# A change to a kernel

A Trainium2 kernel in Tile for eight cores. Each change is traced through the code before it is run; then its result is given, and at the end why.

## The inputs

From the reference program:

~~~python
D_MODEL = 1024
BATCH = 1
SEQ = 512
DEPTH = 2
CHUNK = 64
MIX_WIDTH = D_MODEL
SSM_WIDTH = MIX_WIDTH // 2
SSM_GROUP_CH = 16
SSM_GROUPS = SSM_WIDTH // SSM_GROUP_CH
SSM_STATE = 64
DT_MIN = 1e-3
DT_MAX = 1e-1
ATTN_WIDTH = MIX_WIDTH - SSM_WIDTH
HEAD_DIM = 64
N_HEADS = ATTN_WIDTH // HEAD_DIM
Q_BLOCK = 128
IN_WIDTH = SSM_WIDTH + 3 * ATTN_WIDTH + N_HEADS
PEER_HEADS = 8
PEER_N_KEYS = 128
PEER_EXPERTS = PEER_N_KEYS * PEER_N_KEYS
PEER_TOPK = 16
PEER_QUERY_DIM = 128
PEER_HALF = PEER_QUERY_DIM // 2
PEER_BLOCK = 128
RMS_EPS = 1e-6
kernel_name = "hybrid_s5_fox_peer_trunk"
~~~

The reference program's inputs, by name, type and shape, before any split over the cores:

~~~text
x: bfloat16 [1, 512, 1024]
norm1_g: bfloat16 [2, 1024]
w_in: bfloat16 [2, 1024, 2056]
ssm_lambda_re: bfloat16 [2, 32, 64]
ssm_lambda_im: bfloat16 [2, 32, 64]
ssm_log_dt: bfloat16 [2, 32]
ssm_b_re: bfloat16 [2, 32, 64, 16]
ssm_b_im: bfloat16 [2, 32, 64, 16]
ssm_c_re: bfloat16 [2, 32, 16, 64]
ssm_c_im: bfloat16 [2, 32, 16, 64]
ssm_d: bfloat16 [2, 32, 16]
ssm_w_glu: bfloat16 [2, 512, 512]
ssm_b_glu: bfloat16 [2, 512]
fox_b_f: bfloat16 [2, 8]
g_ssm_out: bfloat16 [2, 512]
g_attn_out: bfloat16 [2, 512]
w_o: bfloat16 [2, 1024, 1024]
norm2_g: bfloat16 [2, 1024]
peer_w_q: bfloat16 [2, 1024, 1024]
peer_keys: bfloat16 [2, 8, 2, 128, 64]
peer_u: bfloat16 [2, 16384, 1024]
peer_v: bfloat16 [2, 16384, 1024]
norm_f: bfloat16 [1024]
~~~

## The kernel

This version passes the check below. Parts that the changes do not touch are left out, as marked.

~~~python
import math
import concourse.bass as bass
from concourse import mybir
F32 = mybir.dt.float32
BF = mybir.dt.bfloat16
U32 = mybir.dt.uint32
ALU = mybir.AluOpType
ACTF = mybir.ActivationFunctionType
AX = mybir.AxisListType
RG = [list(range(8))]
EPS = 1e-6
NEG = -1e30
# ... lines 13 to 29 left out
def kernel(tc, ins, outs):
# ... lines 31 to 33 left out
    clk = dict(PE=0.0, ACT=0.0, DVE=0.0, POOL=0.0, SP=0.0, DMA=0.0)
    W, R, EV = {}, {}, {}
# ... lines 36 to 41 left out
    def free(ap):
        n = 1
        for d in ap.shape[1:]:
            n *= d
        return n
    def note(eng, outs, inns, cost, lat=0.12):
        t = clk[eng]
# ... lines 49 to 58 left out
        clk[eng] = t
# ... lines 60 to 65 left out
    class Eng:
        def __init__(self, e, name):
            self.e, self.n = e, name
        def __getattr__(self, op):
# ... lines 70 to 72 left out
            def g(*a, **k):
# ... lines 74 to 78 left out
                if self.n == "PE":
                    mv = k["rhs"] if op == "matmul" else inns[0]
                    c = free(k["rhs"]) if op == "matmul" else mv.shape[0]
# ... lines 82 to 98 left out
                return f(*a, **k)
            return g
    V, S, G, T = Eng(nc.vector, "DVE"), Eng(nc.scalar, "ACT"), Eng(nc.gpsimd, "POOL"), Eng(nc.tensor, "PE")
    def dma(out_, in_, q="SP"):
        n = free(out_) * out_.shape[0] * 2
        t = clk[q] = clk[q] + 0.5
        for v in (W.get(nm(out_)), R.get(nm(out_))):
            if v:
# ... lines 107 to 113 stand in the diff
    def sig(name, *deps):
        EV[name] = max([now[0]] + [W[nm(x)][0] for x in deps])
    def ready(need):
        t = 0.0
        for x in need or ():
            if isinstance(x, str):
                if x not in EV:
                    return None
# ... lines 122 to 125 left out
    def run(gens):
        st = [[g, None] for g in gens]
        while st:
# ... lines 129 to 140 left out
            now[0] = max(now[0], clk["PE"])
    with ExitStack() as es:
        const = es.enter_context(tc.sbuf_pool(name="const", bufs=1))
        wts = es.enter_context(tc.sbuf_pool(name="wts", bufs=1, reuse_waits="tile"))
        ssm = es.enter_context(tc.sbuf_pool(name="ssm", bufs=1))
        big = es.enter_context(tc.sbuf_pool(name="big", bufs=1, reuse_waits="tile"))
        work = es.enter_context(tc.sbuf_pool(name="work", bufs=1, reuse_waits="tile"))
        two = es.enter_context(tc.sbuf_pool(name="two", bufs=2, reuse_waits="tile"))
        uv_ = es.enter_context(tc.sbuf_pool(name="uv", bufs=16, reuse_waits="tile"))
        pmm = es.enter_context(tc.psum_pool(name="pmm", bufs=4))
        ppo = es.enter_context(tc.psum_pool(name="ppo", bufs=2))
        ptr = es.enter_context(tc.psum_pool(name="ptr", bufs=1))
        def mm_t(name="mm"):
            return pmm.tile([128, 512], F32, tag="mm", name=name)
        def mmb_t(name="mmb"):
            return pmm.tile([128, 1024], BF, tag="mm", name=name)
# ... lines 157 to 162 left out
        def gather(dst, src, pat, kind="rearrange"):
# ... lines 164 to 171 left out
            for d in dst:
                clk["DMA"] = max(clk["DMA"], t + 1.0) + free(d[:]) * d[:].shape[0] * (4 if d[:].dtype == F32 else 2) / 350e3
            for x in dst:
                W[nm(x)] = (clk["DMA"] + 1.2, "DMA")
            for x in src:
                R[nm(x)] = (clk["DMA"], "DMA")
# ... lines 178 to 186 left out
        pre = preS.enter_context(tc.sbuf_pool(name="pre", bufs=1, reuse_waits="tile"))
# ... lines 188 to 191 left out
        G.memset(wraw[:, :, 65:66], 0.0)
# ... lines 193 to 196 left out
        G.memset(identf[:], 1.0)
        G.affine_select(identf[:], identf[:], pattern=[[-1, 128]], compare_op=ALU.is_equal, fill=0.0, base=0, channel_multiplier=1)
# ... lines 199 to 201 left out
        G.memset(neghalf[:], -0.5)
        sg = const.tile([128, 1], F32, name="sg")
        G.memset(sg[0:64, :], 1.0)
        G.memset(sg[64:128, :], -1.0)
        ix = const.tile([128, 81], F32, name="ix")
        kw = dict(channel_multiplier=0, allow_small_or_imprecise_dtypes=True)
        G.iota(ix[:, 0:9], pattern=[[1, 9]], base=0, **kw)
        G.iota(ix[:, 9:17], pattern=[[-1, 8]], base=7, **kw)
        G.iota(ix[:, 17:81], pattern=[[1, 64]], base=0, **kw)
        iota_n = const.tile([128, 128], BF, name="iota_n")
        G.iota(iota_n[:], pattern=[[1, 128]], base=0, **kw)
        cmask = const.tile([128, 128], F32, name="cmask")
        G.memset(cmask[:], 0.0)
        G.affine_select(cmask[:], cmask[:], pattern=[[-1, 128]], compare_op=ALU.is_ge, fill=NEG, base=0, channel_multiplier=1)
        ones_c = const.tile([128, 1], F32, name="ones_c")
        G.memset(ones_c[:], 1.0)
        ones_b = const.tile([1, 128], BF, name="ones_b")
        G.memset(ones_b[:], 1.0)
        id2 = const.tile([64, 16], BF, name="id2")
        G.memset(id2[:], 0.0)
        selb = const.tile([128, 2, 32], BF, name="selb")
        G.memset(selb[:], 0.0)
        sel1 = const.tile([128, 16], F32, name="sel1")
        wpl = const.tile([128, 4, 240], BF, name="wpl")
        G.memset(wpl[:], 0.0)
# ... lines 227 to 231 left out
        MT = ssm.tile([128, 8, 128], F32, name="MT")
        Q1 = ssm.tile([128, 8, 8, 16], F32, name="Q1")
        Q2 = ssm.tile([128, 8, 8, 16], F32, name="Q2")
        WT = ssm.tile([128, 8, 128], F32, name="WT")
        WT2 = ssm.tile([128, 8, 128], F32, name="WT2")
        lam = pre.tile([8, 2, 128], BF, name="lam")
        for c_, nm_ in enumerate(("ssm_lambda_re", "ssm_lambda_im")):
            dma(lam[:, c_, 0:64], ins[nm_].rearrange("l g p -> (l g) p"), "ACT")
        ldt = pre.tile([128, 8], BF, name="ldt")
        dma(ldt[:], ins["ssm_log_dt"][:].rearrange("l g -> (l g)").unsqueeze(0).to_broadcast([128, 8]), "ACT")
        dd = pre.tile([8, 16], BF, name="dd")
        dma(dd[:], ins["ssm_d"][:].rearrange("l g h -> (l g) h"), "ACT")
# ... lines 244 to 248 left out
        for t_, a, b in ((X1b, "ssm_b_re", "ssm_b_im"), (X2b, "ssm_b_im", "ssm_b_re")):
            dma(t_[0:64], ins[a].rearrange("l g p h -> p (l g) h"), "POOL")
            dma(t_[64:128], ins[b].rearrange("l g p h -> p (l g) h"), "POOL")
# ... lines 252 to 260 left out
        for H in range(2):
            xb = work.tile([32, 1024], BF, tag=("th", "ysb")[H], name="xb")
            dma(xb[:], ins["x"][0, bass.ds(pid * 32 + 256 * H, 32), :])
            xbs.append(xb)
        def rstd_of(ssq, P, n, scale, name):
            t = two.tile([128, 4], F32, tag="rs", bufs=6, name=name)
            V.tensor_scalar(t[0:P, 0:n], ssq, scale, EPS, op0=ALU.mult, op1=ALU.add)
            r = two.tile([128, 4], F32, tag="rs", bufs=6, name=name + "r")
            G.tensor_tensor(r[0:P, 0:n], t[0:P, 0:n], neghalf[0:P, 0:n], op=ALU.pow)
            return r
        def sumsq(src, n, acc=None):
            P = src.shape[0]
            junk = work.tile([128, 1024], BF, tag="junk", name="junk")
            if acc is None:
                acc = two.tile([32, 1], F32, tag="ssq", bufs=6, name="ssq")[:]
            S.activation(junk[0:P, 0:n], src, ACTF.Square, accum_out=acc)
            return acc
        def trans8(src, gcol, hi, lo):
# ... lines 279 to 282 left out
            gb = gains[:, gcol : gcol + 8].unsqueeze(2).to_broadcast([128, 8, 32])
            if lo is None:
                V.tensor_tensor(hi, pv3, gb, op=ALU.mult)
                return
            t = work.tile([128, 8, 32], F32, tag="trt", name="trt")
            V.tensor_tensor(t[:], pv3, gb, op=ALU.mult)
            S.copy(hi, t[:])
            V.tensor_tensor(lo, t[:], hi, op=ALU.subtract)
# ... lines 291 to 298 stand in the diff
            for c_ in range(2):
                T.transpose(pp[:, 8 * c_ : 8 * c_ + 8], lam[:, c_, :], identb[0:8, 0:8])
            T.transpose(pp[:, 16:24], dd8[:].rearrange("n s h -> n (s h)"), identb[0:8, 0:8])
            lrli = pre.tile([128, 24], F32, name="lrli")
            V.tensor_copy(lrli[:], pp[:, 0:24])
            lr, li = lrli[:, 0:8], lrli[:, 8:16]
            lrd = pre.tile([128, 8], F32, name="lrd")
            V.tensor_tensor(lrd[:], lr, dt[:], op=ALU.mult)
# ... lines 307 to 309 left out
            def frac(dst, src, shape, t):
                V.tensor_scalar(t, src, MAGIC, MAGIC, op0=ALU.add, op1=ALU.subtract)
                V.tensor_tensor(dst, src, t, op=ALU.subtract)
# ... lines 313 to 318 left out
            def outer(dst, vec, lo, hi):
                n = hi - lo
                V.tensor_tensor(dst, vec.unsqueeze(2).to_broadcast([128, 8, n]), ix[:, lo:hi].unsqueeze(1).to_broadcast([128, 8, n]), op=ALU.mult)
            mag = pre.tile([128, 8, 17], F32, name="mag")
            outer(mag[:], lrd[:], 0, 17)
            S.activation(mag[:], mag[:], ACTF.Exp)
            outer(ang[:, 0, :, 0:17], tu[:], 0, 17)
            outer(ang[:, 0, :, 17:81], t8[:], 17, 81)
            fr3 = work.tile([128, 8, 81], F32, tag="fw", name="fr3")
# ... lines 328 to 330 left out
            S.activation(ang[:], ang[:], ACTF.Sin, scale=TWO_PI_LO)
            shared.update(lrli=lrli, mag=mag, ang=ang)
        def ssm_prep(l):
            ls = slice(4 * l, 4 * l + 4)
            lrli, mag, ang = shared["lrli"], shared["mag"][:, ls, :], shared["ang"][:, :, ls, :]
            lr, li, dcol = lrli[:, 4 * l : 4 * l + 4], lrli[:, 8 + 4 * l : 12 + 4 * l], lrli[:, 16:24]
            def pt_(shape, name):
                return pre.tile(shape, F32, tag=name, name=name)
            if l == 0:
                G.tensor_copy(CN[:, :, 1, 1, :], CN[:, :, 0, 0, :])
                G.tensor_copy(CN[:, :, 1, 0, :], CN[:, :, 0, 1, :])
# ... lines 342 to 345 left out
            CT1x = pt_([128, 4, 64], "CT1x")
            G.memset(CT1x[:], 0.0)
            CT2 = pt_([128, 4, 16], "CT2")
# ... lines 349 to 351 left out
            V.tensor_copy(CT2[:], pc[:, 64:128].rearrange("p (g h) -> p g h", h=16))
            CT1 = CT1x[:, :, 0:16]
            Pi = pt_([128, 4, 17], "Pi")
            Pr = pt_([128, 4, 17], "Pr")
            sPi = pt_([128, 4, 17], "sPi")
            yield [CT2]
            V.tensor_tensor(Pi[:], mag, ang[:, 0, :, 0:17], op=ALU.mult)
            V.tensor_tensor(Pr[:], mag, ang[:, 1, :, 0:17], op=ALU.mult)
            V.tensor_scalar(sPi[:], Pi[:], sg[:, 0:1], None, op0=ALU.mult)
            yield [sPi]
            sc = pt_([128, 8, 4], "sc")
            nr, den, q0, q1, zr, zi, szi, rden = [sc[:, k_, :] for k_ in range(8)]
            ar, ai = Pr[:, :, 1], Pi[:, :, 1]
# ... lines 365 to 368 left out
            yield [sc]
            V.tensor_scalar(nr, ar, 1.0, None, op0=ALU.subtract)
# ... lines 371 to 374 left out
            yield [sc]
            V.tensor_tensor(q0, ai, lr, op=ALU.mult)
            V.tensor_tensor(q1, nr, li, op=ALU.mult)
            V.tensor_tensor(zi, q0, q1, op=ALU.subtract)
            V.tensor_tensor(zi, zi, rden, op=ALU.mult)
            V.tensor_scalar(szi, zi, sg[:, 0:1], None, op0=ALU.mult)
            zrb, szb = zr.unsqueeze(2).to_broadcast([128, 4, 16]), szi.unsqueeze(2).to_broadcast([128, 4, 16])
            Bb1 = pt_([128, 4, 16], "Bb1")
            Bb2 = pt_([128, 4, 16], "Bb2")
            tb = pt_([128, 4, 16], "tb")
            X1, X2 = X1b[:, ls, :], X2b[:, ls, :]
            V.tensor_tensor(Bb1[:], X1, zrb, op=ALU.mult)
            V.tensor_tensor(tb[:], X2, szb, op=ALU.mult)
            V.tensor_tensor(Bb1[:], Bb1[:], tb[:], op=ALU.subtract)
# ... lines 389 to 393 left out
            Vp = pt_([128, 4, 15, 16], "Vp")
            G.memset(Vp[:, :, 8:15, :], 0.0)
            tq = work.tile([128, 4, 8, 16], F32, tag="fw", name="tq")
            SH = [128, 4, 8, 16]
            def pw(t, lo):
                return t[:, :, lo : lo + 8].unsqueeze(3).to_broadcast(SH)
            def hb(t):
                return t.unsqueeze(2).to_broadcast(SH)
# ... lines 402 to 407 stand in the diff
                T.transpose(pw_[:, 128 * g : 128 * g + 128], Vp[:, g, 0:8, :].rearrange("p e h -> p (e h)"), identf[:])
            pwv = pw_[:].rearrange("p (g a q) -> p g a q", g=4, a=2)
            S.copy(WT[:, ls, :], pw_[:].rearrange("p (g q) -> p g q", g=4))
            w2 = WT2[:, ls, :].rearrange("p g (a q) -> p g a q", a=2)
            S.copy(w2[:, :, 0, :], pwv[:, :, 1, :])
            S.activation(w2[:, :, 1, :], pwv[:, :, 0, :], ACTF.Copy, scale=-1.0)
            V.tensor_copy(SIN[:, ls, :], ang[:, 0, :, 17:81])
            V.tensor_copy(COS[:, ls, :], ang[:, 1, :, 17:81])
            V.tensor_copy(DEC[:, ls], mag[:, :, 8])
            khl = pre.tile([64, 4, 240], BF, tag="khl", name="khl")
            for gp_ in range(2):
# ... lines 419 to 423 left out
                S.copy(kv, pk[0:64, 0:480])
                V.tensor_tensor(kv[32:64], pk[32:64, 0:480], kv[32:64], op=ALU.subtract)
            yield [khl]
            pm = mm_t("pmT")
            for g in range(4):
                for s in range(8):
                    T.matmul(pm[:, 128 * g + 16 * s : 128 * g + 16 * s + 16], lhsT=khl[:, g, 16 * (7 - s) : 16 * (15 - s)], rhs=id2[:], start=True, stop=True)
            for g in range(4):
# ... lines 432 to 447 stand in the diff
        for H in range(2):
            hs.append(big.tile([32, 1024], F32, tag="h", bufs=2, name="h"))
        def start():
            ssq = const.tile([128, 4], F32, name="ssq4")
            xT = [big.tile([128, 8, 256], BF, tag="xall", bufs=2, name="xT") for H in range(2)]
            L[0]["x"] = xT
            yield [grow]
            gp = tr_t(BF)
            T.transpose(gp[:, 0:16], grow[:], identb[0:16, 0:16])
            V.tensor_copy(gains[:, 0:16], gp[:, 0:16])
            for t in range(4):
                sumsq(xnat[:, t, :], 1024, ssq[:, t : t + 1])
# ... lines 460 to 466 stand in the diff
            V.tensor_copy(rbc[:], r4[:])
            yield [wraw]
# ... lines 469 to 475 stand in the diff
            yield [rbc]
            prb = mm_t("prb")
            for t in range(4):
                T.matmul(prb[:, 128 * t : 128 * t + 128], lhsT=rbc[:, t : t + 1].to_broadcast([128, 128]), rhs=identf[:], start=True, stop=True)
            S.copy(RB, prb[:])
            sig("x0", whi)
        def small():
# ... lines 483 to 487 left out
            for H in range(2):
                G.tensor_copy(hs[H][:], xbs[H][:])
# ... lines 490 to 493 left out
            gp = tr_t(BF)
            T.transpose(gp[:, 0:32], grow2[:], identb[0:32, 0:32])
            V.tensor_copy(gains[:, 16:48], gp[:, 0:32])
        def loads(l):
            d = L[l]
            if l == 1:
                yield "proj0_1"
# ... lines 501 to 507 stand in the diff
            dma(d["bglu"][:], ins["ssm_b_glu"][l].unsqueeze(0))
            sig("wglu%d" % l, d["wglu"], d["bglu"])
            kn = two.tile([128, 8, 2, 64], BF, tag="ur", name="kn")
            dma(kn[:], ins["peer_keys"][l].rearrange("h a n d -> n h a d"))
            kbd = wts.tile([128, 8, 2, 128], BF, tag="kbd", name="kbd")
            d["kbd"] = kbd
            G.memset(kbd[:], 0.0)
# ... lines 515 to 520 left out
            S.copy(kbd[64:128, :, 1, :], pkv[64:128])
# ... lines 522 to 526 left out
            sig("wo%d" % l, d["wo"])
# ... lines 528 to 533 left out
            sig("loads%d" % l, d["wq"])
        def utrans(l):
            d = L[l]
            d["UT"] = []
            for e in range(16):
                if l == 1:
                    yield "v0_3_%d" % (e // 2)
                    ur = two.tile([128, 1024], BF, tag="ur", name="ur")
# ... lines 542 to 544 left out
                else:
                    EV["u0e%d" % e] = W["u0_%d" % e][0]
                    yield "u0e%d" % e
                    urv = ubuf[:, e % 8, :]
                pu = ut_t() if e % 2 == 0 else mmb_t("utr")
                for k in range(8):
                    T.transpose(pu[:, 128 * k : 128 * k + 128], urv[:, 128 * k : 128 * k + 128], identb[:])
                if l == 0 and e < 8:
# ... lines 553 to 560 stand in the diff
            sig("ut%d" % l)
        def norm1(l, H):
            d = L[l]
            yield "h%d_%d" % (l, H)
            h = hs[H]
            r = rstd_of(sumsq(h[:], 1024), 32, 1, 1.0 / 1024, "r1")
            yield [r]
            xn = work.tile([32, 1024], F32, tag="fw", name="xn")
# ... lines 569 to 571 left out
            xa = big.tile([128, 8, 8, 32], BF, tag="xall", bufs=2, name="xa")
            gather([xa], [xh], ["R p k t -> S p R k t"], "repeat")
            d.setdefault("x", []).append(xa)
            sig("x%d_%d" % (l, H), xa)
        def mixer(l, H):
            d = L[l]
# ... lines 578 to 581 left out
            if H == 1:
                yield "mix%d_0" % l
            W = d["w"]
            nA = len(W)
# ... lines 586 to 589 left out
            if H == 0:
# ... lines 591 to 593 left out
                G.memset(d["vaug"][:, :, 64:65], 1.0)
            kaug, vaug, Zall = d["kaug"], d["vaug"], d["Zall"]
            def proj(dst, c0, c1):
                i = 0
                for k in range(8):
                    for a in range(nA):
                        T.matmul(dst, lhsT=W[a][:, k, c0:c1], rhs=xm(k), start=(i == 0), stop=(i == 8 * nA - 1))
                        i += 1
            def scaled(dst, src, P0, P1, eng=None):
                if l == 0:
                    V.tensor_tensor(dst, src, RB[P0:P1, c_], op=ALU.mult)
                else:
                    S.copy(dst, src)
            pkf = mm_t("pkf")
            proj(pkf[0:65, 0:256], 0, 65)
            fw = work.tile([128, 4, 256], F32, tag="fw", name="fw")
            fa, fm, fr_ = [fw[64:65, q_, :] for q_ in range(3)]
# ... lines 611 to 614 left out
            S.preload_act_table_set("natural_log_exp_and_others")
            S.activation(fa, fsrc, ACTF.Abs, bias=fbf[64:65, l : l + 1])
            V.tensor_scalar(fm, fsrc, fbf[64:65, l : l + 1], 0.0, op0=ALU.add, op1=ALU.min)
            S.activation(fa, fa, ACTF.Exp, scale=-1.0)
            S.activation(fa, fa, ACTF.Ln, bias=1.0)
            scaled(kaug[0:64, c_], pkf[0:64, 0:256], 0, 64)
            V.tensor_tensor(fa, fa, fm, op=ALU.subtract)
            init = 0.0 if H == 0 else kaug[64:65, 255:256]
            V.tensor_tensor_scan(kaug[64:65, c_], ones_c[64:65, 0:1].to_broadcast([1, 256]), fa, init, op0=ALU.mult, op1=ALU.add)
# ... lines 624 to 626 left out
            qaug = work.tile([65, 256], F32, tag="qaug", name="qaug")
            G.memset(qaug[64:65, :], 8.0)
# ... lines 629 to 632 left out
            G.tensor_copy(uhl[0:64, :], utf[:])
            V.tensor_tensor(uhl[64:128, :], utf[:], uhl[0:64, :], op=ALU.subtract)
# ... lines 635 to 639 left out
            sig("proj%d_%d" % (l, H))
# ... lines 641 to 647 left out
            S.copy(Uc[:].rearrange("p g c -> p (g c)"), pu_[:, 0:128])
# ... lines 649 to 653 left out
            S.copy(va[:, :, 0:64], pvv)
            V.tensor_tensor(va[:, :, 65:129], pvv, va[:, :, 0:64], op=ALU.subtract)
            yield [kaug, qaug]
            Ps = []
            for jj in range(2):
# ... lines 659 to 662 left out
                mx = two.tile([128, 1], F32, tag="mx", name="mx")
                V.tensor_reduce(mx[:], ps[:, 0:n], axis=AX.X, op=ALU.max)
                nb = two.tile([128, 1], F32, tag="nb", name="nb")
                V.tensor_scalar(nb[:], mx[:], -0.125, None, op0=ALU.mult)
                P = two.tile([128, 512], BF, tag="P", name="P")
                S.activation(P[:, 0:n], ps[:, 0:n], ACTF.Exp, bias=nb[:, 0:1], scale=0.125)
# ... lines 669 to 678 left out
            ls = slice(4 * l, 4 * l + 4)
            pxv = px[:, 0:256].rearrange("p (a g c) -> p a g c", a=2, g=4)
            V.tensor_tensor(Z[:], pxv[:, 0], COS[:, ls, cs], op=ALU.mult)
            V.tensor_tensor(Z2[:], pxv[:, 1], SIN[:, ls, cs], op=ALU.mult)
            V.tensor_tensor(Z[:], Z[:], Z2[:], op=ALU.add)
            for g in range(4):
                n = 4 * l + g
                init = 0.0 if H == 0 else Zall[:, g, 31:32]
                V.tensor_tensor_scan(Zall[:, g, cs], DEC[:, n : n + 1].to_broadcast([128, 32]), Z[:, g, :], init, op0=ALU.mult, op1=ALU.add)
            ZC = work.tile([128, 4, 32], F32, tag="ZC", name="ZC")
            ZS = work.tile([128, 4, 32], F32, tag="ZS", name="ZS")
            if H == 0:
                G.memset(ZC[:, :, 0:1], 0.0)
                G.memset(ZS[:, :, 0:1], 0.0)
            o0 = 1 - H
            a0, a1 = (0, 31) if H == 0 else (31, 63)
            V.tensor_tensor(ZC[:, :, o0:32], Zall[:, :, a0:a1], COS[:, ls, a0:a1], op=ALU.mult)
            V.tensor_tensor(ZS[:, :, o0:32], Zall[:, :, a0:a1], SIN[:, ls, a0:a1], op=ALU.mult)
            yield Ps
            PT = work.tile([128, 4, 256], BF, tag="PT", name="PT")
            for jj in range(2):
                j = 2 * H + jj
                pt = tr_t(BF)
# ... lines 702 to 708 stand in the diff
                o_ = py[0:32, 128 * g : 128 * g + 128]
                T.matmul(o_, lhsT=Uc[:, g, :], rhs=MT[:, n, :], start=True, stop=False)
                T.matmul(o_, lhsT=ZC[:, g, :], rhs=Q1[:, n].rearrange("p s h -> p (s h)"), start=False, stop=False)
                T.matmul(o_, lhsT=ZS[:, g, :], rhs=Q2[:, n].rearrange("p s h -> p (s h)"), start=False, stop=True)
            ysb = work.tile([32, 8, 64], F32, tag="ysb", name="ysb")
            S.activation(ysb[:].rearrange("p s (g h) -> p g s h", g=4), py[0:32, :].rearrange("p (g s h) -> p g s h", g=4, s=8), ACTF.Gelu_apprx_tanh)
            yield [PT]
            att = work.tile([32, 8, 64], F32, tag="att", name="att")
            for jj in range(2):
# ... lines 718 to 725 left out
                rz = two.tile([32, 4, 1], F32, tag="rz", name="rz")
                V.reciprocal(rz[:], pov[:, :, 64:65])
                V.tensor_tensor(att[:, 4 * jj : 4 * jj + 4, :], pov[:, :, 0:64], rz[:].to_broadcast([32, 4, 64]), op=ALU.mult)
            ain = work.tile([32, 8, 64], F32, tag="ain", name="ain")
            sin_ = work.tile([32, 8, 64], F32, tag="sin", name="sin")
            gather([sin_, ain], [ysb, att], ["R (S q) s f -> S (q s) R f", "R t S f -> S t R f"])
            d["in%d" % H] = (sin_, ain)
            sig("mix%d_%d" % (l, H))
            sig("a2a%d_%d" % (l, H), ain, sin_)
        def token(l, H):
            d = L[l]
            hl = l == 0
            yield "a2a%d_%d" % (l, H)
            if H == 1:
                yield "tok%d_0" % l
            h = hs[H]
            sin_, ain = d["in%d" % H]
            gv = sin_[:].rearrange("p R f -> p (R f)")
            av = ain[:].rearrange("p R f -> p (R f)")
            pg = tr_t(F32)
            for k in range(4):
                T.transpose(pg[:, 32 * k : 32 * k + 32], gv[:, 128 * k : 128 * k + 128], identf[0:32, 0:32])
            ghl = work.tile([128, 2, 128], BF, tag="ghl", name="ghl")
# ... lines 749 to 754 stand in the diff
            nA = 2 if hl else 1
            for k in range(4):
                for a in range(nA):
                    T.matmul(pz[0:32, :], lhsT=ghl[:, a, 32 * k : 32 * k + 32], rhs=d["wglu"][:, k, :], start=False, stop=(k == 3 and a == nA - 1))
# ... lines 759 to 768 stand in the diff
            trans8(mixed, 32 + 8 * l, mhl[:, :, 0, :], mhl[:, :, 1, :] if hl else None)
            yield [mhl, "wo%d" % l]
            sq2 = []
            for hf in range(2):
                c_ = slice(512 * hf, 512 * hf + 512)
                pw2 = mm_t("pwo")
                for k in range(8):
                    lt = mhl[:, k].rearrange("p a t -> p (a t)") if hl else mhl[:, k, 0, :]
                    T.matmul(pw2[0 : 32 * nA, :], lhsT=lt, rhs=d["wo"][:, k, c_], start=(k == 0), stop=(k == 7))
                V.tensor_tensor(h[:, c_], h[:, c_], pw2[0:32, :], op=ALU.add)
                if hl:
                    V.tensor_tensor(h[:, c_], h[:, c_], pw2[32:64, :], op=ALU.add)
                sq2.append(sumsq(h[:, c_], 512))
            V.tensor_tensor(sq2[0], sq2[0], sq2[1], op=ALU.add)
            r2 = rstd_of(sq2[0], 32, 1, 1.0 / 1024, "r2")
            hn = work.tile([32, 1024], F32, tag="mixed", name="hn")
            V.tensor_scalar(hn[:], h[:], r2[0:32, 0:1], None, op0=ALU.mult)
            yield [hn]
            hh_ = work.tile([128, 8, 32], BF, tag="hh", name="hh")
            hlo = work.tile([128, 8, 32], BF, tag="hlo", name="hlo") if hl else None
            trans8(hn, 16 + 8 * l, hh_[:], hlo[:] if hl else None)
# ... lines 790 to 796 stand in the diff
            for hh in range(8):
                for k in range(8):
                    for a in range(nA):
                        T.matmul(pq[:, 32 * hh : 32 * hh + 32], lhsT=wq[:, k, 128 * hh : 128 * hh + 128], rhs=(hh_, hlo)[a][:, k, :], start=(k == 0 and a == 0), stop=(k == 7 and a == nA - 1))
# ... lines 801 to 808 stand in the diff
                for a in range(nA):
                    T.matmul(psc[32 * hg : 32 * hg + 32, 256 * h2_ : 256 * h2_ + 256], lhsT=qhl[:, a, hh, :], rhs=d["kbd"][:, hh].rearrange("p a n -> p (a n)"), start=(a == 0), stop=(a == nA - 1), tile_position=(0, 32 * hg))
            sc_ = work.tile([128, 4, 128], F32, tag="sc", name="sc")
# ... lines 812 to 825 stand in the diff
            cand = work.tile([128, 2, 16, 16], F32, tag="sc", name="cand")
            tv = top[:].rearrange("p (h a) i -> p h a i", a=2)
            SH4 = [128, 2, 16, 16]
# ... lines 829 to 843 stand in the diff
            S.activation(ex[:], ex[:], ACTF.Exp)
            es_ = work.tile([128, 2, 1], F32, tag="es", name="es")
            V.tensor_reduce(es_[:], ex[:], axis=AX.X, op=ALU.add)
            V.reciprocal(es_[:], es_[:])
            V.tensor_tensor(D[:, 2], ex[:], es_[:].to_broadcast([128, 2, 16]), op=ALU.mult)
            pij = work.tile([128, 2, 2, 16], U32, tag="pij", name="pij")
            V.tensor_scalar(pij[:, 0], pos[:], 4, None, op0=ALU.logical_shift_right)
            V.tensor_scalar(pij[:, 1], pos[:], 15, None, op0=ALU.bitwise_and)
            pijf = work.tile([128, 2, 2, 16], BF, tag="pijf", name="pijf")
# ... lines 853 to 865 stand in the diff
                    sl_ = slice(32 * hg, 32 * hg + 32)
                    T.transpose(pd[sl_, 32 * q_ : 32 * q_ + 32], D[sl_, q_].rearrange("p a b -> p (a b)"), identb[sl_, sl_], tile_position=(32 * hg, 32 * hg))
            DT = work.tile([128, 3, 32], F32, tag="DT%d" % H, name="DT")
            V.tensor_copy(DT[:].rearrange("p a b -> p (a b)"), pd[:, 0:96])
            d["DT%d" % H] = DT
            sig("dt%d_%d" % (l, H), DT)
        lateP = {}
        def prep1():
# ... lines 874 to 876 left out
            lateP["p"] = es.enter_context(tc.sbuf_pool(name="late", bufs=2, reuse_waits="tile"))
            sig("late")
        def u_stage(l, H):
            d = L[l]
            yield "hall%d_%d" % (l, H)
            if H == 1:
                yield "u%d_0" % l
            hall = d["hall%d" % H]
# ... lines 885 to 888 left out
            for e in range(16):
                if e % 2 == 0:
                    yield "ut%d_%d" % (l, e + 1)
                    pa = mm_t("pa")
                for k in range(8):
                    T.matmul(pa[:, 256 * (e % 2) : 256 * (e % 2) + 256], lhsT=d["UT"][e][:, k, :], rhs=hall[:, :, k, :], start=(k == 0), stop=(k == 7))
                if e % 2 == 1:
                    S.activation(act[:, e - 1 : e + 1, :].rearrange("p e t -> p (e t)"), pa[:], ACTF.Gelu_apprx_tanh)
                    if H == 1:
                        for e2 in (e - 1, e):
                            vt = uv_.tile([128, 1024], BF, tag="uv", name="vt")
# ... lines 900 to 902 left out
            sig("u%d_%d" % (l, H), act)
        def g_stage(l):
            d = L[l]
            yield "tok%d_1" % l
            yield "late"
            gbuf = big.tile([128, 4, 8, 16, 16], BF, tag="wo", name="gbuf")
            late = lateP["p"]
            for j in range(4):
                H = j // 2
                if j % 2 == 0:
                    yield "dt%d_%d" % (l, H)
                if j >= 2:
                    yield "c%d_%d" % (l, j - 2)
                DT = d["DT%d" % H]
                gs, gr = gbuf[:, j % 2], gbuf[:, 2 + j % 2]
                for b4 in range(4):
# ... lines 919 to 927 stand in the diff
                    pgt = mm_t("pgt")
                    for t4, (A, B) in enumerate(AB):
                        T.matmul(pgt[:, 128 * t4 : 128 * t4 + 128], lhsT=B[:], rhs=A[:], start=True, stop=True)
                    dst = gs.rearrange("p S n i -> p i (S n)")[:, 4 * b4 : 4 * b4 + 4, :]
                    S.copy(dst, pgt[:].rearrange("p (t n) -> p t n", t=4))
                    yield [gbuf] if b4 % 2 else None
                gather([gr], [gs], ["R p S n i -> S p R n i"])
                d["gr%d" % j] = gr
                sig("g%d_%d" % (l, j), gbuf)
        def c_stage(l):
            d = L[l]
            for j in range(4):
                H = j // 2
                yield "g%d_%d" % (l, j)
                yield "u%d_%d" % (l, H)
                if j >= 2:
                    yield "v%d_%d" % (l, j - 2)
                gr = d["gr%d" % j]
                cf = lateP["p"].tile([128, 16, 8, 16], BF, tag="cf", bufs=2, name="cf")
                av_ = d["act%d" % H][:].rearrange("p n (R j i) -> p R n j i", R=8, j=2)
                for R_ in range(8):
                    V.tensor_tensor(cf[:, :, R_, :], av_[:, R_, :, j % 2, :], gr[:, R_], op=ALU.mult)
                d["cf%d" % j] = cf
                sig("c%d_%d" % (l, j), cf)
        def v_stage(l):
            d = L[l]
            yield "u%d_1" % l
            for j in range(4):
                yield "c%d_%d" % (l, j)
                cf = d["cf%d" % j]
                po1 = po_t("po1")
                po2 = po_t("po2")
                for e in range(16):
                    for hf, pp_ in ((0, po1), (1, po2)):
                        T.matmul(pp_[:], lhsT=cf[:, e].rearrange("p R i -> p (R i)"), rhs=d["VT"][e][:, 512 * hf : 512 * hf + 512], start=(e == 0), stop=(e == 15))
                    if e % 2 == 1:
                        sig("v%d_%d_%d" % (l, j, e // 2))
# ... lines 965 to 971 stand in the diff
                sig("v%d_%d" % (l, j))
                sig("pr%d_%d" % (l, j), pr)
        def r_stage(l, H):
            d = L[l]
            yield "pr%d_%d" % (l, 2 * H)
            yield "pr%d_%d" % (l, 2 * H + 1)
            h = hs[H]
            for hf in range(2):
                c_ = slice(512 * hf, 512 * hf + 512)
                pp_ = mm_t("psum")
                for jj in range(2):
                    T.matmul(pp_[0:32, :], lhsT=selb[:, jj, :], rhs=d["pr%d" % (2 * H + jj)][:, c_], start=(jj == 0), stop=(jj == 1))
                V.tensor_tensor(h[:, c_], h[:, c_], pp_[0:32, :], op=ALU.add)
            sig("h%d_%d" % (l + 1, H), h)
        def final(H):
            yield "h2_%d" % H
            nfb = work.tile([32, 1024], BF, tag="sc", name="nfb")
            if True:
                dma(nfb[:], ins["norm_f"][:].unsqueeze(0).to_broadcast([32, 1024]))
            h = hs[H]
            r = rstd_of(sumsq(h[:], 1024), 32, 1, 1.0 / 1024, "rf")
# ... lines 993 to 995 left out
            gather([fall], [fo], ["R p d -> S p R d"], "repeat")
            yield [fall]
            nc.sync.dma_start(out=out[0, 256 * H : 256 * H + 256].rearrange("(R r) d -> r R d", r=32), in_=fall[:])
        def prep0():
# ... lines 1000 to 1002 left out
                V.tensor_tensor(wpl[:, g, 112:128], identf[:, 16 * g : 16 * g + 16], identf[:, 64 + 16 * g : 80 + 16 * g], op=ALU.add)
            yield [lam, ldt, dd]
            ssm_pre0()
            yield [CN, X1b, X2b]
            yield from ssm_prep(0)
        with tc.manual_schedule(engines={mybir.EngineType.PE, mybir.EngineType.Activation}):
            gens = [start(), prep0(), small(), loads(0)]
# ... lines 1010 to 1016 stand in the diff
            run(gens)
~~~

## The check

Each version is built for the chip and then run in the instruction-level simulator with its race detector on. The run must end, and the outputs must be finite and agree with the reference within bounds. A version can fail by a data race, a semaphore race, a deadlock, NaN or inf, wrong values, a read of memory that it has not written, or a refusal by the build. The simulator fills memory that was never written with NaN and refuses most reads of bytes that still belong to an earlier tile. Tile gives a tile its slot at its first write; tiles of one tag take their slots in the order in which the code first writes them, while other ready work may be reordered; a deadlock over slots is found when the kernel is built.

## Change 1, to the kernel above

~~~diff
--- before.py
+++ after.py
@@ -107,7 +107,8 @@
                 t = max(t, v[0])
         if q == "SP":
             clk[q] = t
-        clk["DMA"] = max(clk["DMA"], t) + max(0.05, n / 340e3)
+        c = n / 340e3 * (2.4 if out_.shape[-1] * 2 < 512 else 1.0)
+        clk["DMA"] = max(clk["DMA"], t) + max(0.05, c)
         W[nm(out_)] = (clk["DMA"] + 1.6, "DMA")
         {"SP": nc.sync, "ACT": nc.scalar, "POOL": nc.gpsimd}[q].dma_start(out=out_, in_=in_)
     now = [0.0]
@@ -291,8 +292,8 @@
         shared = {}
         def ssm_pre0():
             dd8 = pre.tile([8, 8, 16], BF, name="dd8")
-            G.tensor_copy(dd8[:], dd[:].unsqueeze(1).to_broadcast([8, 8, 16]))
-            G.tensor_copy(lam[:, :, 64:128], lam[:, :, 0:64])
+            V.tensor_copy(dd8[:], dd[:].unsqueeze(1).to_broadcast([8, 8, 16]))
+            V.tensor_copy(lam[:, :, 64:128], lam[:, :, 0:64])
             dt = pre.tile([128, 8], F32, name="dt")
             S.activation(dt[:], ldt[:], ACTF.Exp)
             pp = tr_t(BF)
@@ -402,6 +403,17 @@
             V.tensor_tensor(Vp[:, :, 0:8, :], pw(Pr, 9), hb(Bb1[:]), op=ALU.mult)
             V.tensor_tensor(tq[:], pw(sPi, 9), hb(Bb2[:]), op=ALU.mult)
             V.tensor_tensor(Vp[:, :, 0:8, :], Vp[:, :, 0:8, :], tq[:], op=ALU.subtract)
+            q1_, q2_ = Q1[:, ls], Q2[:, ls]
+            CT2n = pt_([128, 4, 16], "CT2n")
+            V.tensor_scalar(CT2n[:], CT2[:], -1.0, None, op0=ALU.mult)
+            tq = work.tile([128, 4, 8, 16], F32, tag="att", name="tq")
+            G.tensor_tensor(q1_, pw(Pr, 1), hb(CT1), op=ALU.mult)
+            G.tensor_tensor(tq[:], pw(Pi, 1), hb(CT2[:]), op=ALU.mult)
+            G.tensor_tensor(q1_, q1_, tq[:], op=ALU.subtract)
+            tq2 = work.tile([128, 4, 8, 16], F32, tag="ysb", name="tq2")
+            G.tensor_tensor(q2_, pw(Pr, 1), hb(CT2n[:]), op=ALU.mult)
+            G.tensor_tensor(tq2[:], pw(Pi, 1), hb(CT1), op=ALU.mult)
+            G.tensor_tensor(q2_, q2_, tq2[:], op=ALU.subtract)
             yield [Vp]
             pw_ = mm_t("pwT")
             for g in range(4):
@@ -432,16 +444,6 @@
                 n = 4 * l + g
                 V.scalar_tensor_tensor(MT[:, n, :], identf[:], dcol[:, n : n + 1], pm[:, 128 * g : 128 * g + 128], op0=ALU.mult, op1=ALU.add)
             yield [MT]
-            q1_, q2_ = Q1[:, ls], Q2[:, ls]
-            tq = work.tile([128, 4, 8, 16], F32, tag="fw", name="tq")
-            V.tensor_tensor(q1_, pw(Pr, 1), hb(CT1), op=ALU.mult)
-            V.tensor_tensor(tq[:], pw(Pi, 1), hb(CT2[:]), op=ALU.mult)
-            V.tensor_tensor(q1_, q1_, tq[:], op=ALU.subtract)
-            yield [Q1]
-            V.tensor_tensor(q2_, pw(Pr, 1), hb(CT2[:]), op=ALU.mult)
-            tq2 = work.tile([128, 4, 8, 16], F32, tag="fw", name="tq2")
-            V.tensor_tensor(tq2[:], pw(Pi, 1), hb(CT1), op=ALU.mult)
-            V.scalar_tensor_tensor(q2_, q2_, -1.0, tq2[:], op0=ALU.mult, op1=ALU.subtract)
             sig("prep%d" % l, WT2)
         L = [dict(), dict()]
         hs = []
@@ -460,7 +462,7 @@
                 p = mmb_t("xt")
                 for k in range(8):
                     T.transpose(p[:, 128 * k : 128 * k + 128], xnat[:, t, 128 * k : 128 * k + 128], identb[:])
-                V.tensor_copy(xT[t // 2][:, :, 128 * (t % 2) : 128 * (t % 2) + 128], p[:].rearrange("p (k c) -> p k c", k=8))
+                (V.tensor_copy if t % 2 else S.copy)(xT[t // 2][:, :, 128 * (t % 2) : 128 * (t % 2) + 128], p[:].rearrange("p (k c) -> p k c", k=8))
                 yield None
             r4 = rstd_of(ssq[:], 128, 4, 1.0 / 1024, "r4")
             rbc = const.tile([128, 4], F32, name="rbc")
@@ -469,7 +471,7 @@
             whi = wts.tile([128, 8, 258], BF, tag="whi", name="whi")
             L[0]["w"] = [whi, wlo0]
             for k in range(0, 8, 2):
-                wt_ = work.tile([128, 2, 258], F32, tag="sc", name="wt_")
+                wt_ = work.tile([128, 2, 258], F32, tag=("sc", "ain")[k // 2 % 2], name="wt_")
                 V.tensor_tensor(wt_[:], wraw[:, k : k + 2, :], gains[:, k : k + 2].unsqueeze(2).to_broadcast([128, 2, 258]), op=ALU.mult)
                 S.copy(whi[:, k : k + 2, :], wt_[:])
                 V.tensor_tensor(wlo0[:, k : k + 2, :], wt_[:], whi[:, k : k + 2, :], op=ALU.subtract)
@@ -501,7 +503,7 @@
                 whi = wts.tile([128, 8, 258], BF, tag="whi", name="whi")
                 load_wi(1, whi)
                 d["w"] = [whi]
-                yield "tok0_1"
+                yield "psc0_1"
             d["wglu"] = wts.tile([128, 4, 512], BF, tag="wglu", name="wglu")
             dma(d["wglu"][:], ins["ssm_w_glu"][l].rearrange("(k p) c -> p k c", p=128))
             d["bglu"] = wts.tile([1, 512], BF, tag="bglu", name="bglu")
@@ -553,8 +555,10 @@
                     load_u0(e + 8)
                 ut = uv_.tile([128, 8, 128], BF, tag="uv", name="ut")
                 utv = ut[:].rearrange("p k c -> p (k c)")
-                S.copy(utv[:, 0:512], pu[:, 0:512])
-                V.tensor_copy(utv[:, 512:1024], pu[:, 512:1024])
+                if l == 1 and e % 3 == 2:
+                    V.tensor_copy(utv, pu[:])
+                else:
+                    S.copy(utv, pu[:])
                 d["UT"].append(ut)
                 sig("ut%d_%d" % (l, e), ut)
                 yield [d["UT"][max(0, e - 1)]]
@@ -702,7 +706,7 @@
                 for kt in range(j + 1):
                     T.transpose(pt[:, 128 * kt : 128 * kt + 128], Ps[jj][:, 128 * kt : 128 * kt + 128], identb[:])
                 V.tensor_copy(PT[:, 0 : j + 1, 128 * jj : 128 * jj + 128], pt[:, 0 : 128 * (j + 1)].rearrange("p (k q) -> p k q", q=128))
-            yield [ZC, ZS, MT]
+            yield [ZC, ZS, MT, Q2]
             py = mm_t("py")
             for g in range(4):
                 n = 4 * l + g
@@ -749,6 +753,9 @@
             S.copy(ghl[:, 0], pg[:, 0:128])
             if hl:
                 V.tensor_tensor(ghl[:, 1], pg[:, 0:128], ghl[:, 0], op=ALU.subtract)
+            ra = rstd_of(sumsq(av, 512), 32, 1, 1.0 / 512, "ra")
+            mixed = work.tile([32, 1024], F32, tag="mixed", name="mixed")
+            V.tensor_scalar(mixed[:, 512:1024], av, ra[0:32, 0:1], None, op0=ALU.mult)
             yield [ghl, "wglu%d" % l]
             pz = mm_t("pz")
             T.matmul(pz[0:32, :], lhsT=ones_b[:, 0:32], rhs=d["bglu"][:], start=True, stop=False)
@@ -759,10 +766,7 @@
             th = work.tile([32, 512], F32, tag="th", name="th")
             S.activation(th[:], pz[0:32, :], ACTF.Tanh, scale=0.5)
             V.scalar_tensor_tensor(th[:], th[:], 1.0, gv, op0=ALU.add, op1=ALU.mult)
-            ra = rstd_of(sumsq(av, 512), 32, 1, 1.0 / 512, "ra")
             rs = rstd_of(sumsq(th[:], 512), 32, 1, 0.25 / 512, "rsm")
-            mixed = work.tile([32, 1024], F32, tag="mixed", name="mixed")
-            V.tensor_scalar(mixed[:, 512:1024], av, ra[0:32, 0:1], None, op0=ALU.mult)
             V.tensor_scalar(mixed[:, 0:512], th[:], rs[0:32, 0:1], 0.5, op0=ALU.mult, op1=ALU.mult)
             yield [mixed]
             mhl = work.tile([128, 8, 2, 32], BF, tag="mhl", name="mhl")
@@ -790,7 +794,8 @@
             hall = big.tile([128, 8, 8, 32], BF, tag="hall", bufs=2, name="hall")
             gather([hall], [hh_], ["R p k t -> S p R k t"], "repeat")
             d["hall%d" % H] = hall
-            yield [hh_, "loads%d" % l] + ([hlo] if hl else [])
+            sig("hall%d_%d" % (l, H), hall)
+            yield [hh_, "loads%d" % l] + ([hlo] if hl else []) + (["psc%d_0" % l] if H else [])
             qhl = work.tile([128, 2, 8, 32], BF, tag="qhl", name="qhl")
             pq = mm_t("pq")
             wq = d["wq"]
@@ -801,8 +806,17 @@
             S.copy(qhl[:, 0].rearrange("p h t -> p (h t)"), pq[:, 0:256])
             if hl:
                 V.tensor_tensor(qhl[:, 1].rearrange("p h t -> p (h t)"), pq[:, 0:256], qhl[:, 0].rearrange("p h t -> p (h t)"), op=ALU.subtract)
-            sig("hall%d_%d" % (l, H), hall)
-            yield [qhl]
+            d["qhl%d" % H] = qhl
+            sig("qhl%d_%d" % (l, H), qhl)
+            sig("tok%d_%d" % (l, H))
+        def router(l, H):
+            d = L[l]
+            hl = l == 0
+            nA = 2 if hl else 1
+            yield "qhl%d_%d" % (l, H)
+            if H == 1:
+                yield "rt%d_0" % l
+            qhl = d["qhl%d" % H]
             psc = mm_t("psc")
             for hh in range(8):
                 hg, h2_ = hh // 2, hh % 2
@@ -812,14 +826,21 @@
             S.copy(sc_[:].rearrange("p r n -> p (r n)"), psc[:])
             top = work.tile([128, 4, 16], F32, tag="top", name="top")
             tix = work.tile([128, 4, 16], U32, tag="tix", name="tix")
-            sig("tok%d_%d" % (l, H))
-            for q_ in range(4):
-                s2 = two.tile([128, 128], F32, tag="s2", name="s2")
-                V.max(top[:, q_, 0:8], sc_[:, q_, :])
-                V.max_index(tix[:, q_, 0:8], top[:, q_, 0:8], sc_[:, q_, :])
-                V.match_replace(s2[:], top[:, q_, 0:8], sc_[:, q_, :], NEG)
-                V.max(top[:, q_, 8:16], s2[:])
-                V.max_index(tix[:, q_, 8:16], top[:, q_, 8:16], s2[:])
+            sig("psc%d_%d" % (l, H))
+            for qq in range(0, 4, 2):
+                qs = (qq, qq + 1)
+                s2 = [two.tile([128, 128], F32, tag="c2", name="s2") for q_ in qs]
+                for q_ in qs:
+                    V.max(top[:, q_, 0:8], sc_[:, q_, :])
+                for q_ in qs:
+                    V.max_index(tix[:, q_, 0:8], top[:, q_, 0:8], sc_[:, q_, :])
+                for q_ in qs:
+                    V.match_replace(s2[q_ - qq][:], top[:, q_, 0:8], sc_[:, q_, :], NEG)
+                yield [s2[1]]
+                for q_ in qs:
+                    V.max(top[:, q_, 8:16], s2[q_ - qq][:])
+                for q_ in qs:
+                    V.max_index(tix[:, q_, 8:16], top[:, q_, 8:16], s2[q_ - qq][:])
                 yield [tix]
             tixf = work.tile([128, 4, 16], BF, tag="tixf", name="tixf")
             V.tensor_copy(tixf[:], tix[:])
@@ -829,15 +850,20 @@
             V.tensor_tensor(cand[:], tv[:, :, 0, :].unsqueeze(3).to_broadcast(SH4), tv[:, :, 1, :].unsqueeze(2).to_broadcast(SH4), op=ALU.add)
             best = work.tile([128, 2, 16], F32, tag="best", name="best")
             pos = work.tile([128, 2, 16], U32, tag="pos", name="pos")
+            cq = [cand[:, q_].rearrange("p i j -> p (i j)") for q_ in range(2)]
+            c2 = [two.tile([128, 256], F32, tag="c2", bufs=2, name="c2") for q_ in range(2)]
             for q_ in range(2):
-                cq = cand[:, q_].rearrange("p i j -> p (i j)")
-                c2 = two.tile([128, 256], F32, tag="c2", bufs=1, name="c2")
-                V.max(best[:, q_, 0:8], cq)
-                V.max_index(pos[:, q_, 0:8], best[:, q_, 0:8], cq)
-                V.match_replace(c2[:], best[:, q_, 0:8], cq, NEG)
-                V.max(best[:, q_, 8:16], c2[:])
-                V.max_index(pos[:, q_, 8:16], best[:, q_, 8:16], c2[:])
-                yield [pos]
+                V.max(best[:, q_, 0:8], cq[q_])
+            for q_ in range(2):
+                V.max_index(pos[:, q_, 0:8], best[:, q_, 0:8], cq[q_])
+            for q_ in range(2):
+                V.match_replace(c2[q_][:], best[:, q_, 0:8], cq[q_], NEG)
+            yield [c2[1]]
+            for q_ in range(2):
+                V.max(best[:, q_, 8:16], c2[q_][:])
+            for q_ in range(2):
+                V.max_index(pos[:, q_, 8:16], best[:, q_, 8:16], c2[q_][:])
+            yield [pos]
             D = work.tile([128, 3, 2, 16], BF, tag="D", name="D")
             ex = work.tile([128, 2, 16], F32, tag="ex", name="ex")
             V.tensor_tensor(ex[:], best[:], best[:, :, 0:1].to_broadcast([128, 2, 16]), op=ALU.subtract)
@@ -853,13 +879,15 @@
             V.tensor_copy(pijf[:], pij[:])
             txv = tixf[:].rearrange("p (h a) i -> p h a i", a=2)
             for a in range(2):
-                eq = two.tile([128, 2, 16, 16], BF, tag="c2", bufs=1, name="eq")
+                eq = two.tile([128, 2, 16, 16], BF, tag="c2", bufs=2, name="eq")
+                E_ = G
                 for q_ in range(2):
                     V.tensor_tensor(eq[:, q_], pijf[:, a, q_, :].unsqueeze(2).to_broadcast([128, 16, 16]), iota_n[:, 0:16].unsqueeze(1).to_broadcast([128, 16, 16]), op=ALU.is_equal)
-                V.tensor_tensor(eq[:], eq[:], txv[:, :, a, :].unsqueeze(2).to_broadcast(SH4), op=ALU.mult)
+                E_.tensor_tensor(eq[:], eq[:], txv[:, :, a, :].unsqueeze(2).to_broadcast(SH4), op=ALU.mult)
                 with nc.allow_low_precision("one-hot sums of small integers are exact"):
                     V.tensor_reduce(D[:, a], eq[:], axis=AX.X, op=ALU.add)
                 yield [D]
+            sig("rt%d_%d" % (l, H))
             pd = tr_t(BF)
             for q_ in range(3):
                 for hg in range(4):
@@ -919,9 +947,10 @@
                     AB = []
                     for t4 in range(4):
                         t_ = 16 * (j % 2) + 4 * b4 + t4
-                        A = late.tile([128, 128], BF, tag="A", bufs=7, name="A")
-                        B = late.tile([128, 128], BF, tag="B", bufs=7, name="B")
-                        V.tensor_scalar(A[:], iota_n[:], DT[:, 0, t_ : t_ + 1], None, op0=ALU.is_equal)
+                        pool_ = t4 % 2 == 1
+                        A = late.tile([128, 128], BF, tag="AP" if pool_ else "A", bufs=4, name="A")
+                        B = late.tile([128, 128], BF, tag="B", bufs=6, name="B")
+                        (G if pool_ else V).tensor_scalar(A[:], iota_n[:], DT[:, 0, t_ : t_ + 1], None, op0=ALU.is_equal)
                         V.tensor_scalar(B[:], iota_n[:], DT[:, 1, t_ : t_ + 1], DT[:, 2, t_ : t_ + 1], op0=ALU.is_equal, op1=ALU.mult)
                         AB.append((A, B))
                     yield [B]
@@ -965,7 +994,7 @@
                         yield None
                 part = lateP["p"].tile([128, 1024], BF, tag="part", name="part")
                 S.copy(part[:, 0:512], po1[:])
-                V.tensor_copy(part[:, 512:1024], po2[:])
+                S.copy(part[:, 512:1024], po2[:])
                 pr = lateP["p"].tile([128, 1024], BF, tag="pr", name="pr")
                 gather([pr], [part], ["R (S i) d -> S (R i) d"])
                 d["pr%d" % j] = pr
@@ -1010,7 +1039,7 @@
             for l in range(2):
                 if l == 1:
                     gens += [norm1(1, 0), norm1(1, 1)]
-                gens += [r_stage(l, 0), r_stage(l, 1), token(l, 0), token(l, 1), mixer(l, 0), mixer(l, 1), g_stage(l), c_stage(l)]
+                gens += [r_stage(l, 0), r_stage(l, 1), token(l, 0), token(l, 1), mixer(l, 0), mixer(l, 1), router(l, 0), router(l, 1), g_stage(l), c_stage(l)]
                 if l == 0:
                     gens += [loads(1)]
             gens += [prep1(), u_stage(0, 0), u_stage(0, 1), v_stage(0), u_stage(1, 0), u_stage(1, 1), v_stage(1), utrans(0), utrans(1), final(0), final(1)]
~~~

### Trace

1. Hunks in order:
   - `dma`: cost model only, local `c`.
   - `ssm_pre0`: two copies move from Pool to Vector (`dd8`, `lam`).
   - `ssm_prep`: Q1/Q2 move ahead of `yield [Vp]`, onto Pool. New `CT2n` in `pre`; `tq` in tag "att", `tq2` in "ysb". The old block with `yield [Q1]` goes.
   - `start`: the xT copy alternates Scalar/Vector; `wt_` alternates "sc"/"ain".
   - `loads(1)`: waits "psc0_1".
   - `utrans`: one whole-bank copy per tile.
   - `mixer`: the wait gains Q2.
   - `token`: `ra`/`mixed` move earlier, `hall` is signalled earlier, the routing half becomes `router`, and `qhl`, `psc` and `rt` events appear.
   - Top-k: pairs, with `s2`, `c2`, `eq` all in tag "c2", 2 bufs.
   - `eq` multiply goes to Pool.
   - `g_stage`: tags A 4, AP 4, B 6; odd A on Pool.
   - `v_stage`: second part copy on Scalar.
   - `gens`: routers added.

2. Q1/Q2 arithmetic. Old: `q2_ = -(Pr*CT2) - Pi*CT1`. New: `Pr*CT2n - Pi*CT1` with `CT2n = -CT2`. Equal. q1 is unchanged. The name `tq` is rebound only after the last `Vp` subtraction used the earlier one. All operands are fp32 SBUF tiles of [128,4,8,16], so Pool touches no PSUM. `CT2n` is written by `V.tensor_scalar(CT2n[:], CT2[:], -1.0, ...)` before its read.

3. Consecutive Pool instructions are no barrier between Q7 cores, the Trainium skill says in its GPSIMD reference. Does `q1_ - tq` read another core's partitions? Each op is partition-aligned, so core k reads only what core k wrote; the dependencies are also tracked by Tile, which makes the semaphores.

4. Tags "att" and "ysb". `tq` and `tq2` are 4·8·16·4 = 2048 bytes; `att` and `ysb` are 8·64·4 = 2048. Can `tq2` stall against `xb` for H=1, which also holds "ysb"? The reader of `xb` is `G.tensor_copy(hs[H][:], xbs[H][:])` in `small`, perhaps traced later than `tq2`. That copy needs only the load and the `h` slot, neither dependent on `tq2`, and Pool is outside `manual_schedule` (PE and Activation only), so it may run first. No cycle. For prep1, the layer-0 `att` and `ysb` are read by the mixer's layer-0 gather, which does not depend on prep1's `tq`, and no layer-0 work needs the layer-1 half of Q1.

5. Removed waits. `yield [MT]` stays; `yield [Q1]` goes. These yields steer trace order and are not hardware waits. The mixer's matmuls read Q1 and Q2 with tracked dependencies, and `yield [ZC, ZS, MT, Q2]` delays them. `W = d["w"]` in `mixer` is local, so `ready` still sees the outer table `W`.

6. `start`. `wt_` is 2·258·4 = 2064 bytes. k = 0,2,4,6 give "sc","ain","sc","ain"; each tile is read by Scalar and Vector inside the same trip, so k=4 reuses "sc" after k=0's readers. `ain` grows by 16 bytes before padding and `CT2n` adds 256 bytes; the pool total cannot be formed from the printed lines, and growth is small. The xT copies read bf16 PSUM on Scalar and write SBUF, which is legal.

7. `loads(1)`. Old `tok0_1` stood after the `sc_` copy; `psc0_1` now stands there. The layer-0 `kbd` is last read by the `psc` matmuls of H=1, traced before that event, so the memset of the new `kbd` follows its release. `wq` and `wglu` are last read earlier. The lines placing layer-1 `wo` are left out; the gate is at the same place in the routing work.

8. `tok` now fires before routing. What does token H=1 overwrite early? `mixed`, `hn`, `hh`, `hlo`, `ghl` and `mhl` of H=0 are all read by the time `pq` is issued, hence before `tok`. `qhl` has one buffer and router 0 still needs it: `(["psc%d_0" % l] if H else [])` closes this, since `psc_0` is signalled after router 0's score matmuls. Router 0 needs only `qhl_0`, signalled without that wait, so no generator cycle.

9. Early `mixed`. Order of "mixed" tiles is mixed0, hn0, mixed1, hn1; mixed1 is behind `tok_0`, after `trans8(hn, ...)`. The second half is written before the yield and the first half after it, so `trans8(mixed, ...)` reads only written bytes.

10. Early `hall` event. `u_stage` waits for `hall` and UT, and for H=1 also for `u%d_0`. `gather` sets the table entry for `hall`, so `sig` finds its name. `act` of layer 1, H=0 comes behind `h1_0`, needing `pr0_1` and thus `c0_1`. The tag of `act` is on left-out lines.

11. Routers. Router 1 waits `rt_0`, signalled before the `pd` transposes. Can it overwrite `D` first? From `sig("rt...")` to `sig("dt...")` there is no yield, so router 0's transposes and DT copy are traced first. `sc_`, `top`, `tix`, `best` and `pos` of H=0 are likewise read by then. Router(1,0) could mix with router(0,1) only if layer 1 overtook; its path goes through `loads1`, layer-0 experts and a mixer, while router(0,1) has only local work, so an inversion looks remote.

12. Tag "c2" by hand. qq=0 takes slots 0,1 for `s2`; qq=2 needs both, whose last readers are the second `max`/`max_index` of qq=0, already traced. c2[0], c2[1] follow those readers, then eq for a=0 and a=1. At most two are live. Sizes: 512, 1024, 2·256·2 = 1024. Space: old 2·512+1024, new 2·1024, both 2048 bytes. Each `match_replace` fills its tile before `max` reads it, and `s2[q_ - qq]` gives 0,1 in both trips. Results land in the same `top`/`tix` columns.

13. Pool `eq`. SBUF bf16 in place, with indices at most 127 times 0 or 1: exact. Vector's reduction waits by tracked dependency.

14. `g_stage`. Slots 4+4+6 = 14, as 7+7 before. Per b4: A twice, AP twice, B four times. b4=0 takes B 0-3; b4=1 takes 4,5, then 0,1, released by b4=0's matmuls, already traced; b4=3 follows the same rotation. One group needs four B of six, so no cycle. Pool `tensor_scalar` with is_equal has an fp32 [128,1] scalar; the Trainium skill does not say that Pool refuses this operation.

15. `utrans`/`v_stage`. Scalar now sits in manual order: the layer-1 `ut` e waits for VT[e], last read by the j=3 matmuls traced before `v0_3_{e//2}`. No Scalar instruction precedes its producer. One 2 KiB bank per copy; both `part` halves are still written.

16. Weighing: no race, since each engine move keeps tracked tiles. The riskiest access is `qhl` of H=1 against router 0, closed by the added "psc%d_0" wait; second is the "ysb" reuse over `xb`, closed by Pool's freedom to reorder. What remains is left-out `wo` placement and slot rotation. The forecast is a pass.

Verdict before the run: it passes the check (chance of passing: 78 in 100).

### Result

The version passed the check.

## Why change 1 passed

A near version deadlocked:

~~~text
concourse.bass_interp.DeadlockException: Deadlock detected!
Tile kbd_1967 (needed by I-1968, InstMemset from kernel.py::99) is waiting for a slot of tag 'kbd' (without tag= or offset=, a tile's tag is its name) of pool 'wts' (bufs=1); all of that tag's slots are held by kbd_236.
Tile qaug_3300 (needed by I-3301, InstMemset from kernel.py::99) is waiting for a slot of tag 'qaug' (without tag= or offset=, a tile's tag is its name) of pool 'work' (bufs=1); all of that tag's slots are held by qaug_2911.
[cut]
~~~

From that version to this one:

~~~diff
--- before.py
+++ after.py
@@ -504,5 +504,5 @@
                 load_wi(1, whi)
                 d["w"] = [whi]
-                yield "tok0_1"
+                yield "psc0_1"
             d["wglu"] = wts.tile([128, 4, 512], BF, tag="wglu", name="wglu")
             dma(d["wglu"][:], ins["ssm_w_glu"][l].rearrange("(k p) c -> p k c", p=128))
~~~

It could most easily have broken at layer 1's `kbd`, whose tag has one slot in `wts`. The change fires `sig("tok%d_%d" % (l, H))` before routing and moves the `psc` matmuls, which read `d["kbd"]`, into `router`. A `loads(1)` gated on `tok0_1` can then trace `G.memset(kbd[:], 0.0)` and the `S.copy` into `kbd` before router(0,1)'s `psc` matmuls.

The near version has exactly that gate. Its message says `kbd_1967`, needed by the `InstMemset`, waits for the slot held by `kbd_236`. The printed code makes one `kbd` per layer, so the holder is layer 0's tile; `token` for H=1 waits for `psc0_0` before it signals `tok0_1`, so the readers that can be traced after this gate are the H=1 score matmuls. Likely they are stuck behind work in the manually ordered PE or Activation streams that needs the new tile. The message is cut, so the rest of the cycle is not shown; the `qaug` wait is probably a consequence.

`yield "psc0_1"` keeps it right: that event is signalled after the `psc` matmuls and the `sc_` copy, so every layer-0 reader of `kbd` is traced first. Before the change, `tok0_1` itself stood there. The rule, from the code and the message: where a one-slot tile's last reader would otherwise be stuck behind work in the manually ordered PE or Activation streams that needs the tile's successor, the reader must be traced before that work.

The trace in hindsight. The forecast was right. Step 7 decided it: the old `tok0_1` stood after the `sc_` copy, `psc0_1` now stands there, and the last layer-0 `kbd` matmuls are traced before it. Step 4's "no layer-0 work needs the layer-1 half of Q1" holds for reads of Q1, but it passes over `yield "late"` in `g_stage(0)`: `prep1` signals that event after opening the `late` pool, on lines partly left out, so layer-0 work does wait on `prep1`. Step 16 ranked `qhl` and the "ysb" reuse above `kbd`, though the near version broke on `kbd`. Step 7's `wo` and step 10's `act` tag rest on left-out lines; step 11's "an inversion looks remote" and step 15's "No Scalar instruction precedes its producer" are not proved by the printed lines. The pass settles these doubts for this build in the simulator, as well as the space sum that step 6 left open; runs on a chip are not run.

To carry over. When a change moves an event earlier or splits readers into another generator, list every waiter on that event and check that each one-slot tile it rewrites has had its last reader traced first in the manually ordered engines.
